# A change to a kernel

A Trainium2 kernel in raw Bass. Each change is traced through the code before it is run; then its result is given, and at the end why.

## The inputs

From the reference program:

~~~python
D_MODEL = 1024
BATCH = 1
SEQ = 512
DEPTH = 1
SSM_WIDTH = 512
SSM_GROUP = 16
SSM_GROUPS = SSM_WIDTH // SSM_GROUP
SSM_STATE = 64
DT_MIN = 0.001
DT_MAX = 0.1
N_HEADS = 8
N_KV_HEADS = 2
HEAD_DIM = 64
Q_PER_KV = N_HEADS // N_KV_HEADS
ATTN_WIDTH = N_HEADS * HEAD_DIM
KV_WIDTH = N_KV_HEADS * HEAD_DIM
WINDOW = 128
BLOCK = 128
SPLITS = (SSM_WIDTH,
          SSM_WIDTH + ATTN_WIDTH,
          SSM_WIDTH + ATTN_WIDTH + KV_WIDTH,
          SSM_WIDTH + ATTN_WIDTH + 2 * KV_WIDTH,
          SSM_WIDTH + ATTN_WIDTH + 2 * KV_WIDTH + D_MODEL)
IN_COLS = SSM_WIDTH + ATTN_WIDTH + 2 * KV_WIDTH + 2 * D_MODEL
N_GROUPS = 4
EXPERTS_PER_GROUP = 4
N_EXPERTS = N_GROUPS * EXPERTS_PER_GROUP
TOP_K = 2
D_EXPERT = 256
EPS = 1e-6
NEG = -1e30
kernel_name = "hybrid_s5_swa_sink_hmoe"
~~~

The reference program's inputs, by name, type and shape:

~~~text
x: float32 [1, 512, 1024]
norm_mix: float32 [1, 1024]
w_in: float32 [1, 1024, 3328]
ssm_lam_re: float32 [1, 32, 64]
ssm_lam_im: float32 [1, 32, 64]
ssm_log_dt: float32 [1, 32]
ssm_b_re: float32 [1, 32, 64, 16]
ssm_b_im: float32 [1, 32, 64, 16]
ssm_c_re: float32 [1, 32, 16, 64]
ssm_c_im: float32 [1, 32, 16, 64]
ssm_d: float32 [1, 512]
w_ssm_glu_val: float32 [1, 512, 1024]
w_ssm_glu_gate: float32 [1, 512, 1024]
q_norm: float32 [1, 64]
k_norm: float32 [1, 64]
attn_sinks: float32 [1, 8]
w_attn_up: float32 [1, 512, 1024]
w_out: float32 [1, 1024, 1024]
norm_ffn: float32 [1, 1024]
w_coarse: float32 [1, 1024, 4]
w_fine: float32 [1, 1024, 16]
w_expert_up: float32 [1, 16, 1024, 512]
w_expert_down: float32 [1, 16, 256, 1024]
~~~

## The kernel

This version passes the check below. Parts that the changes do not touch are left out, as marked.

~~~python
import math
from contextlib import ExitStack
import concourse.bass as bass
from concourse import mybir
F32 = mybir.dt.float32
F32R = mybir.dt.float32r
I32 = mybir.dt.int32
U32 = mybir.dt.uint32
ALU = mybir.AluOpType
ACT = mybir.ActivationFunctionType
AX_X = mybir.AxisListType.X
P = 128
# ... lines 13 to 19 left out
def hybrid_layer(nc, x, norm_mix, w_in, lam_re, lam_im, log_dt, b_re, b_im, c_re, c_im, d_skip,
                 w_glu_val, w_glu_gate, q_norm, k_norm, sinks, w_attn_up, w_out, norm_ffn,
                 w_coarse, w_fine, w_up, w_down, out):
    SEQ, D = x.shape[1], x.shape[2]
    DC = D // P
    TT = SEQ // P
# ... lines 26 to 29 left out
    ST = GROUPS * STATE // P
    SPC = ST // CT_
    SUB = 4
    CH = SEQ // SUB
    TCH = 2 * GCH
    HEADS, HD = sinks.shape[1], q_norm.shape[1]
    KVH = 2
    QPK = HEADS // KVH
    AW = HEADS * HD
    KW = KVH * HD
    NG = w_coarse.shape[2]
    NE = w_fine.shape[2]
    EPG = NE // NG
    DE = w_down.shape[2]
    UP_N = 2 * DE
    CAP = P
    MORE = SEQ // CAP - 1
    EARLY = 2
    NQ = 2 * KVH * QPK // 2
    assert CH == P and TCH * SUB == P and SPC * TCH == P and HD * 2 == P and UP_N == 512
    h2_rows = nc.dram_tensor("h2_rows", [SEQ, D], F32, kind="Internal").ap()
    y_rows = nc.dram_tensor("y_rows", [NE * CAP, D], F32, kind="Internal").ap()
    y_all = nc.dram_tensor("y_all", [NE * SEQ, D], F32, kind="Internal").ap()
    with ExitStack() as ctx:
        def sb(name, shape, dt=F32):
            return ctx.enter_context(nc.sbuf_tensor(name, shape, dt))
        def sem(name):
            return ctx.enter_context(nc.semaphore(name))
        SLOT = DC * 512
        DOWN = 2 * D
# ... lines 60 to 66 stand in the diff
        arenas = [sb("arena_front", [P, n_front]), sb("arena_back", [P, sum(sizes.values()) - n_front])]
        at, off = {}, 0
        for name, n in sizes.items():
            at[name] = off
            off += n
        def part(name, start, size, /, **dims):
            o = at[name] + start
            v = arenas[0][:, o:o + size] if name in front else arenas[1][:, o - n_front:o - n_front + size]
            if dims:
                v = v.rearrange("row (%s) -> row %s" % (" ".join(dims), " ".join(dims)),
                                **{k: d for k, d in list(dims.items())[1:]})
            return v
        def rounded(name, where, start, shape):
            return nc.alloc_sbuf_tensor_at(name, shape, F32R, offset=arena_at + 4 * (at[where] + start))
        raw = [part("raw", s * PIECE, PIECE) for s in range(2)]
        places = [("pair", 0), ("pair", 2 * PIECE), ("ht", 0), ("ht", 2 * PIECE)]
        w_high = [rounded(f"w_high{s}", name, o, [P, PIECE]) for s, (name, o) in enumerate(places)]
        w_low = [rounded(f"w_low{s}", name, o + PIECE, [P, PIECE]) for s, (name, o) in enumerate(places)]
        h_high = rounded("h_high", "ht", 0, [P, DC, SEQ])
# ... lines 86 to 92 stand in the diff
        ffn_gain = part("kt", 0, D)
        x2 = part("uz", 0, SLOT, t=TT, d=D)
        ts_gate = part("gs", 0, SLOT, m=DC, t=SEQ)
        ta_gate = part("ga", 0, SLOT, m=DC, t=SEQ)
        uT = part("uz", 0, CT_ * 512, c=CT_, j=SUB, n=CH)
        zT = part("uz", 0, CT_ * 512, c=CT_, t=SEQ)
        qT = part("qy", 0, 4 * 512, h=4, t=SEQ)
        u4 = part("u4", 0, ST * CH, s=ST, n=CH)
        qk_raw = [part("att", 256 * i, 256, h=4, d=HD) for i in range(2)]
        qk_sq = [part("att", 512 + 256 * i, 256, h=4, d=HD) for i in range(2)]
        qk_nrm = [part("att", 1024 + 256 * i, 256, h=4, d=HD) for i in range(4)]
        v_tok = part("v", 0, TT * KW, t=TT, n=KW)
        kT = part("kt", 0, KVH * SEQ, g=KVH, t=SEQ)
        probs = [part("att", 1024 * i, 1024, h=QPK, k=2 * P) for i in range(2)]
        pT = part("att", 2048, 1024, f=2, h=QPK, q=P)
        def R(i):
            return part("att", i * P, P)[0:ST, :]
        o = 0
        ssm = {}
        for name, n in [("Bre", 512), ("Bim", 512), ("Cre", 512), ("Cim", 512), ("CL", 2 * SPC * (SUB + 1) * TCH), ("toep", 512), ("Ec", 512), ("Es", 512),
                        ("w1T", 1024), ("w1", 1024)] + [(f"t{i}", 512) for i in range(4)] + [("Sre", 512), ("Sim", 512)]:
            ssm[name] = (o, n)
            o += n
        def spart(name, start=0, size=None, /, **dims):
            return part("ssm", ssm[name][0] + start, size or ssm[name][1], **dims)
# ... lines 118 to 122 left out
        Ec, Es = spart("Ec", q=SPC, n=CH), spart("Es", q=SPC, n=CH)
        w1T = spart("w1T", f=2, q=SPC, n=P)
        w1 = spart("w1", f=2, q=SPC, i=SUB, c=TCH)
        tb = [spart(f"t{i}", q=SPC, n=CH) for i in range(4)]
# ... lines 127 to 138 stand in the diff
        ones = sb("ones", [P, P])
        slot_no = sb("slot_no", [P, CAP])
        neg_dist = sb("neg_dist", [P, 2 * P])
# ... lines 142 to 159 left out
        c_exp = part("ga", 0, 1024, f=2, c=CT_, g=2, p=STATE)
# ... lines 161 to 167 left out
        rt = part("att", 0, 12 * TT * NE, f=12, t=TT, e=NE)
        lg = part("att", 768, TT * (NG + NE), t=TT, n=NG + NE)
        rs_ = sb("rs_", [P, 16, TT])
        tg = rounded("tg", "att", 1024, [P, NE, TT, 4])
# ... lines 172 to 176 left out
        gate_all = sb("gate_all", [P, NE])
# ... lines 178 to 182 left out
        pj = [bank("pj0"), bank("pj1")]
        tp = [bank("tp0"), bank("tp1")]
        sc = [bank("sc0"), bank("sc1")]
        mb = [bank("m0"), bank("m1")]
# ... lines 187 to 191 left out
        ring_loaded = [sem(f"ring_loaded{s}") for s in range(4)]
        raw_loaded = [sem("raw_loaded0"), sem("raw_loaded1")]
        high_done, low_done_v, low_done_p = sem("high_done"), sem("low_done_v"), sem("low_done_p")
# ... lines 195 to 201 stand in the diff
        xn_done = sem("xn_done")
        hT_done = sem("hT_done")
        pj_full, tp_full = sem("pj_full"), sem("tp_full")
# ... lines 205 to 225 left out
        route_done, flag_done = sem("route_done"), sem("flag_done")
        dve_chain, act_chain, pool_chain = sem("dve_chain"), sem("act_chain"), sem("pool_chain")
        pick_done, idx_full, idx_done = (sem(n) for n in ("pick_done", "idx_full", "idx_done"))
# ... lines 229 to 234 stand in the diff
        rows_back = [sem(f"rows_back{t}") for t in range(TT)]
        idx_taken = sem("idx_taken")
        gather_turn = sem("gather_turn")
# ... lines 238 to 248 left out
        for i in range(2 * DC + 1):
# ... lines 250 to 255 left out
            if i % 2 == 1:
                tp_order += [("pt", i // 2, f) for f in range(2 if i // 2 >= KVH else 1)]
# ... lines 258 to 264 left out
        G0 = KV0 + 2 * KW
        pieces = [("in", 0), ("in", 256), ("in", KV0), ("in", SSM_W), ("in", SSM_W + 256)] + \
                 [("in", G0 + 256 * i) for i in range(DC)] + [("merge", P * m) for m in range(DC)] + \
                 [("out", 256 * i) for i in range(D // 256)]
        NP = len(pieces)
        P_U, P_QKV, P_G, P_M, P_OUT = 0, 2, 5, 5 + DC, 5 + 2 * DC
        NOUT = NP - P_OUT
        on_pool = [n for n in range(NP) if n == 0 or P_G <= n < P_M]
        on_dve = [n for n in range(NP) if n not in on_pool]
# ... lines 274 to 279 stand in the diff
            if n < P_QKV:
                eng.wait_ge(pj_full, pj_order.index(("u", 2 * n + 1)) + 1)
            elif n < P_G:
# ... lines 283 to 285 left out
            elif n < P_OUT:
                eng.wait_ge(mg_full, 3 * (n - P_M + 1))
            else:
                eng.wait_ge(pj_full, n_pj + NOUT * (TT - 1) + n - P_OUT + 1)
# ... lines 290 to 296 left out
        def split_high(n):
            nc.scalar.wait_ge(raw_loaded[n % 2], piece_loads(n))
            if n >= P_OUT + 2:
                piece_used(nc.scalar, P_OUT - 1)
# ... lines 301 to 303 left out
            nc.scalar.activation(w_high[split_place(n)][:, 0:z], raw[n % 2][:, 0:z], ACT.Copy).then_inc(high_done, 1)
        def split_low(eng, n):
            eng.wait_ge(high_done, n + 1)
            z = piece_size(n)
# ... lines 308 to 313 stand in the diff
            return [w[split_place(n)][:, 0:z].rearrange(pat, **dims) for w in (w_high, w_low)]
        def merge_banks(m):
            return [pj[0], sc[0], mb[0]] if m % 2 == 0 else [pj[1], sc[1], mb[1]]
        def merge_tmp(m):
            return part("att", (m % 2) * 1536, 1536, f=3, t=SEQ)
# ... lines 319 to 323 left out
        def _(sp):
            for t in range(TT):
                sp.dma_start(x_in[:, t, :], x[0, t * P:(t + 1) * P, :]).then_inc(x_loaded[t], 16)
            def load_piece(n):
                kind, c0 = pieces[n]
                if n >= 2:
                    low_ready(sp, n - 2)
                done = raw_loaded[n % 2]
                if kind == "merge":
                    v = raw[n % 2][:, 0:1536].rearrange("p (f k n) -> p f k n", f=3, k=4)
                    for f, w in enumerate((w_glu_gate, w_glu_val, w_attn_up)):
                        sp.dma_start(v[:, f], w[0, :, c0:c0 + P].rearrange("(k p) n -> p k n", p=P)).then_inc(done, 16)
                else:
                    w = w_in if kind == "in" else w_out
                    sp.dma_start(raw[n % 2].rearrange("p (k n) -> p k n", k=DC),
# ... lines 339 to 341 left out
            for f, m in enumerate((b_re, b_im)):
                v = m[0].rearrange("(s g) p h -> g p s h", g=2)
                for gl in range(2):
                    sp.dma_start(b_raw[gl * STATE:(gl + 1) * STATE, f], v[gl]).then_inc(small_loaded, 16)
            for f, m in enumerate((c_re, c_im)):
                sp.dma_start(c_raw[:, f], m[0].rearrange("(c g) h p -> (g h) c p", c=CT_)).then_inc(small_loaded, 16)
            sp.dma_start(d_col[:], d_skip[0].rearrange("(k p) -> p k", p=P)).then_inc(small_loaded, 16)
            for h in range(2):
                sp.dma_start(qg[h * HD:(h + 1) * HD, 0:1], q_norm[0].rearrange("(p o) -> p o", o=1)).then_inc(small_loaded, 16)
                sp.dma_start(qg[h * HD:(h + 1) * HD, 1:2], k_norm[0].rearrange("(p o) -> p o", o=1)).then_inc(small_loaded, 16)
            sp.dma_start(sink[:], sinks[0:1, :].broadcast_to([P, HEADS])).then_inc(small_loaded, 16)
            sp.dma_start(rw[:, :, 0:NG], w_coarse[0].rearrange("(k p) n -> p k n", p=P)).then_inc(small_loaded, 16)
            sp.dma_start(rw[:, :, NG:NG + NE], w_fine[0].rearrange("(k p) n -> p k n", p=P)).then_inc(small_loaded, 16)
            load_piece(2)
            load_piece(3)
            sp.wait_ge(uT_done, CT_)
            for j in range(SUB):
                for q in range(SPC):
                    sp.dma_start(u4[j * TCH:(j + 1) * TCH, q::SPC, :],
                                 uT[q * TCH:(q + 1) * TCH, :, j, :]).then_inc(u4_loaded, 16)
            for n in range(4, NP):
                if n == P_OUT:
                    sp.wait_ge(zy_low, 2)
# ... lines 365 to 371 stand in the diff
                sp.dma_start(ring[e].rearrange("p (k n) -> p k n", k=DC),
                             w_up[0, e].rearrange("(k p) n -> p k n", p=P)).then_inc(ring_loaded[e], 16)
            with sp.Fori(0, NE // 4 - 1) as i:
                for r in range(4):
                    sp.wait_ge(up_full, i * 4 + (r + 1))
                    sp.dma_start(ring[r].rearrange("p (k n) -> p k n", k=DC),
# ... lines 378 to 385 stand in the diff
                with sp.Fori(0, MORE) as j:
                    with sp.Fori(0, NE) as e:
                        sp.wait_ge(o_dn, j * NE + e + 1)
                        sp.dma_start(ring[0].rearrange("p (k n) -> p k n", k=DC),
                                     w_up[0, bass.ds(e, 1)].rearrange("e (k p) n -> p (e k) n", p=P)).then_inc(o_w, 16)
                        sp.dma_start(down[0], w_down[0, bass.ds(e, 1)].rearrange("e (k p) n -> p (e k) n", p=P)).then_inc(o_w, 16)
            for t in range(TT):
                sp.wait_ge(sum_done, t + 1)
                sp.dma_start(out[0, t * P:(t + 1) * P, :], x2[:, t, :]).then_inc(out_stored, 16)
            sp.wait_ge(out_stored, 16 * TT)
            for b in range(2):
                sp.wait_ge(y_stored[b], 8 * NE)
            for t in range(TT):
                sp.wait_ge(h2_stored[t], 16)
        @block.gpsimd
        def _(g):
# ... lines 402 to 436 left out
            def rotations(c):
# ... lines 438 to 445 left out
                while m < CH // 2:
# ... lines 447 to 451 left out
                    g.tensor_tensor(Ec[:, :, 2 * m:2 * m + 1], tq[:, 0], tq[:, 1], ALU.subtract)
# ... lines 453 to 462 left out
                    g.tensor_tensor(Ec[:, :, m + 1:2 * m], tq[:, 0], tq[:, 1], ALU.subtract)
# ... lines 464 to 479 left out
            def gather(e2, e, n_free):
                if n_free is not None:
                    g.wait_ge(xt_full, n_free)
                g.tensor_copy(idx[:, e2:e2 + 1], idx_all[:, bass.ds(e, 1)]).then_inc(idx_taken, 1)
                g.wait_ge(idx_taken, e + 1)
# ... lines 485 to 497 stand in the diff
                        g.indirect_dma_start(gath[2 * t + k], None, rows,
                                             bass.IndirectOffsetOnAxis(dest[:, k, t:t + 1], 0)).then_inc(rows_back[t], 16)
            g.wait_ge(flag_done, 1)
            over = g.value_load(flag[0:1, 0:1], min_val=0, max_val=1)
            with g.If(over > 0):
                with g.Fori(0, MORE * NE) as b:
                    g.wait_ge(o_idx, b + 1)
                    g.sem_inc(gather_turn, 1)
                    g.indirect_dma_start(xg[0], None, h2_rows,
                                         bass.IndirectOffsetOnAxis(idx[:, 0:1], 0)).then_inc(o_gath, 16)
                g.wait_ge(o_st, 16 * MORE * NE)
                for b in range(2):
                    g.wait_ge(y_stored[b], 8 * NE)
                g.dma_start(y_all[0:NE * CAP, :], y_rows).then_inc(o_copy, 16)
                g.wait_ge(o_copy, 16)
                rows_of_tokens(y_all)
            with g.If(over < 1):
                for b in range(2):
                    g.wait_ge(y_stored[b], 8 * NE)
                g.wait_ge(dn_full, NE)
                rows_of_tokens(y_rows)
        @block.scalar
        def _(act):
# ... lines 521 to 523 left out
            act.dma_start(mix_gain, norm_mix[0:1, :].broadcast_to([P, D])).then_inc(mix_gain_loaded, 16)
# ... lines 525 to 528 left out
            act.activation(R(6), R(2), ACT.Exp, scale=float(SUB)).then_inc(prm_act, 1)
# ... lines 530 to 535 left out
            act.activation(R(8), R(9), ACT.Sin, scale=-1.0, bias=halfpi[0:ST, :]).then_inc(prm_act, 1)
            for n in range(2 * TT):
# ... lines 538 to 540 left out
                act.activation(h_high[:, 4 * f:4 * f + 4, t * P:(t + 1) * P], tp[b][:].rearrange("p (k n) -> p k n", k=4),
                               ACT.Copy).then_inc(h_high_done, 1)
                if n in (TT - 1, 2 * TT - 1):
                    split_high(n // TT)
            for c in range(CT_):
                n, b, _ = uses(pj_order, ("u", c))
                act.wait_ge(pj_full, n + 1)
                act.activation(uT[:, c].rearrange("p j n -> p n j"), pj[b][:].rearrange("p (n j) -> p n j", j=SUB),
                               ACT.Copy).then_inc(pj_free[b], 1)
# ... lines 550 to 553 left out
            for j in range(3 * TT):
# ... lines 555 to 559 left out
                act.activation(qk_sq[j % 2][:, 0:W // HD, :], pj[b][:, 0:W], ACT.Square).then_inc(qk_evac, 1)
                if j < TT:
                    act.activation(v_tok[:, j, :], pj[b][:, KW:2 * KW], ACT.Copy).then_inc(v_done, 1)
                act.activation(qk_raw[j % 2][:, 0:W // HD, :], pj[b][:, 0:W], ACT.Copy).then_inc(pj_free[b], 1)
                if j % TT == 0:
                    split_high(P_QKV + 1 + j // TT)
            for i in range(2 * DC + 1):
                if i < 2 * DC:
# ... lines 568 to 570 left out
                    act.activation(dst, pj[b][:], ACT.Tanh, scale=0.5).then_inc(pj_free[b], 1)
# ... lines 572 to 575 left out
                if i % 4 == 0 and i < 2 * DC:
# ... lines 577 to 579 left out
                    for f in range(2):
                        n, b, _ = uses(tp_order, ("w", c, f))
                        act.wait_ge(tp_full, n + 1)
                        act.activation(w1T[:, f], tp[b][:], ACT.Copy).then_inc(tp_free[b], 1)
# ... lines 584 to 598 left out
                if i % 2 == 0 and i >= 2:
# ... lines 600 to 603 left out
                    act.activation(qT[:, 2 * kv:2 * kv + 2, blk * P:(blk + 1) * P],
                                   pj[b][:, 0:2 * P].rearrange("p (h q) -> p h q", h=2), ACT.Copy).then_inc(pj_free[b], 1)
# ... lines 606 to 616 left out
                if i % 2 == 1:
# ... lines 618 to 620 left out
                    for f in range(2 if a >= KVH else 1):
                        n, b, _ = uses(tp_order, ("pt", a, f))
                        act.wait_ge(tp_full, n + 1)
                        act.activation(pT[:, f], tp[b][:], ACT.Copy).then_inc(tp_free[b], 1)
                        act.wait_ge(tp_free[b], uses(tp_order, ("pt", a, f))[2] + 1)
                        act.sem_inc(pT_done, 1)
                if i % 4 == 3:
                    c = i // 4
                    act.wait_ge(y_full, c + 1)
                    act.activation(tb[0], mb[0][:], ACT.Copy).then_inc(y_evac, 1)
                if i % 4 == 0 and i >= 4:
# ... lines 632 to 635 left out
                    act.activation(tb[2], tb[2], ACT.Tanh, scale=GELU_IN).then_inc(z_th, 1)
            act.wait_ge(av_done, NQ)
            piece_used(act, P_M - 1)
            act.activation(h_high[:, 4:8, :], qT, ACT.Copy).then_inc(zy_high, 1)
            act.wait_ge(z_done, CT_)
            act.activation(h_high[:, 0:4, :], zT, ACT.Copy).then_inc(zy_high, 1)
            def merged_high(m):
                act.wait_ge(merged_done, m + 1)
                act.activation(m_high[:, m, :], merge_tmp(m)[:, 1, :], ACT.Copy).then_inc(m_high_done, 1)
            for m in range(DC):
# ... lines 646 to 649 left out
                act.activation(merge_tmp(m)[:, 0, :], merge_banks(m)[0][:], ACT.Tanh, scale=0.25).then_inc(mg_act, 1)
# ... lines 651 to 653 left out
            for n in range(P_OUT + 1, NP):
                split_high(n)
            for t in range(TT):
                act.wait_ge(x2_done, NOUT * (t + 1))
                act.activation(part("att", t % 2 * D, D), x2[:, t, :], ACT.Square, accum_out=ssq[:, TT + t:TT + t + 1]).then_inc(sq_done, 1)
                if t:
                    act.wait_ge(n2_done, t)
# ... lines 661 to 697 stand in the diff
                for b in range(2):
                    act.wait_ge(y_stored[b], 8 * NE)
                with act.Fori(0, MORE) as j:
                    with act.Fori(0, NE) as e:
# ... lines 702 to 708 stand in the diff
                                           scale=gate[:, 0:1]).then_inc(o_y, 1)
                        act.wait_ge(o_y, (j * NE + e + 1) * 2)
                        act.dma_start(y_all[bass.ds((j + 1) * (NE * CAP) + e * CAP, CAP), :], y_out[0]).then_inc(o_st, 16)
                        act.wait_ge(o_st, (j * NE + e + 1) * 16)
        @block.vector
        def _(v):
# ... lines 715 to 727 left out
            def norm2(t):
                v.wait_ge(sq_done, TT + t + 1)
                mean_var(ssq[:, TT + t:TT + t + 1], D)
# ... lines 731 to 811 left out
            v.tensor_copy(prm[:], tp[b][:, 0:7 * ST].rearrange("p (f s) -> p f s", f=7)).then_inc(tp_free[b], 1)
# ... lines 813 to 857 left out
            for f, dst in enumerate((Cre, Cim)):
                n, b, used = uses(tp_order, ("ct", f))
                v.wait_ge(tp_full, n + 1)
                v.tensor_copy(dst, tp[b][:].rearrange("p (s c) -> p s c", c=TCH)).then_inc(tp_free[b], 1)
# ... lines 862 to 927 left out
            def softmax(a):
# ... lines 929 to 932 left out
                if a >= 2:
                    v.wait_ge(tp_full, uses(tp_order, ("pt", a - 2, 1 if (a - 2) >= KVH else 0))[0] + 1)
# ... lines 935 to 947 left out
                tt(st(2), snk, st(0), ALU.subtract).then_inc(m_ready, 1)
# ... lines 949 to 990 left out
            def gelu(c):
# ... lines 992 to 994 left out
                stt(f1, uc, d_col[:, c:c + 1], mb[1][:], ALU.mult, ALU.add).then_inc(yv_done, 1)
# ... lines 996 to 1032 left out
            tt(h_low[:, 4:8, :], qT, h_high[:, 4:8, :].bitcast(F32), ALU.subtract).then_inc(zy_low, 1)
            v.wait_ge(zy_high, 2)
            v.wait_ge(z_done, CT_)
            tt(h_low[:, 0:4, :], zT, h_high[:, 0:4, :].bitcast(F32), ALU.subtract).then_inc(zy_low, 1)
# ... lines 1037 to 1059 left out
            for t in range(TT):
                for p_ in range(NOUT):
                    n = NOUT * t + p_
                    v.wait_ge(pj_full, n_pj + n + 1)
                    xs = x2[:, t, p_ * 256:(p_ + 1) * 256]
                    stt(xs, pj[n % 2][:, 0:256], 0.5, xs, ALU.mult, ALU.add).then_inc(x2_done, 1)
# ... lines 1066 to 1086 left out
            tt(r(0, NG), coarse, bc(col(0), [P, TT, NG]), ALU.subtract).then_inc(r_dve, 1)
# ... lines 1088 to 1103 left out
            tt(s_(6), s_(2), s_(1), ALU.subtract).then_inc(r_dve, 1)
# ... lines 1105 to 1119 left out
            mark(tt(tg[:, :, :, 2], ev(r(8)), tg[:, :, :, 1].bitcast(F32), ALU.subtract))
            settle()
            v.wait_ge(lg_full, TT + 1)
            link(v.tensor_copy(r(10), sc[0][:, 0:TT * NE].rearrange("p (t e) -> p t e", t=TT)))
            link(ts(r(7), r(6), -float(4 * SEQ), float(4 * SEQ), ALU.mult, ALU.add))
            tt(pos[:].rearrange("p e t -> p t e"), r(10), r(7), ALU.add).then_inc(route_done, 1)
            v.wait_ge(route_done, 1)
            for e in range(NE):
                if e >= 2:
                    v.wait_ge(idx_full, e - 1)
                tt(pick[e % 2], bc(slot_no[:].rearrange("p (o n) -> p o n", o=1), [P, TT, CAP]),
                   bc(pos[:, e, :].rearrange("p (t o) -> p t o", o=1), [P, TT, CAP]), ALU.is_equal).then_inc(pick_done, 1)
                if e in (EARLY + 1, NE - 1):
                    k = 0 if e < NE - 1 else 1
                    lo, hi = (0, EARLY) if k == 0 else (EARLY, NE)
                    v.wait_ge(idx_full, hi)
# ... lines 1136 to 1153 stand in the diff
                link(tt(r(9), r(oh), r(10), ALU.mult))
                link(v.tensor_reduce(s_(12), r(9), AX_X, ALU.add))
                link(stt(s_(11), s_(11), float(CAP), s_(12), ALU.mult, ALU.add))
                for j in range(1, MORE + 1):
                    link(ts(s_(13), s_(12), float(j * CAP), float((NE - 1) * CAP), ALU.is_ge, ALU.mult))
                    link(tt(s_(11), s_(11), s_(13), ALU.add))
                link(v.tensor_copy(dest[:, k, :], s_(11)))
# ... lines 1161 to 1173 stand in the diff
                    v.wait_ge(y_stored[b], 8 * NE)
                with v.Fori(0, MORE) as j:
                    ts(pos[:], pos[:], float(-CAP), None, ALU.add).then_inc(o_pos, 1)
                    v.wait_ge(o_pos, j + 1)
                    v.sem_inc(gather_turn, 1)
                    with v.Fori(0, NE) as e:
                        tt(pick[0], bc(slot_no[:].rearrange("p (o n) -> p o n", o=1), [P, TT, CAP]),
                           bc(pos[:, bass.ds(e, 1), :].rearrange("p e (t o) -> p (e t) o", o=1), [P, TT, CAP]),
                           ALU.is_equal).then_inc(o_pick, 1)
                        v.wait_ge(o_idxf, j * NE + e + 1)
                        v.tensor_copy(idx[:, 0:1], sc[0][:, 128:129])
                        v.tensor_reduce(gate[:, 0:1], sc[0][:, 129:131], AX_X, ALU.add).then_inc(o_idx, 1)
                        v.wait_ge(o_xt, j * NE + e + 1)
                        for f in range(2):
                            v.tensor_copy(xgT[0][:, 4 * f:4 * f + 4, :], tp[f][:].rearrange("p (k n) -> p k n", k=4)
                                          ).then_inc(o_xtd, 1)
                        v.wait_ge(o_th, j * NE + e + 1)
                        stt(a1_e[0], th_e[0], 1.0, pj[0][:, 0:DE], ALU.add, ALU.mult).then_inc(o_act, 1)
                        v.wait_ge(o_act, (j * NE + e) * 2 + 1)
                        stt(act_e[0], a1_e[0], 0.5, pj[0][:, DE:UP_N], ALU.mult, ALU.mult).then_inc(o_act, 1)
# ... lines 1194 to 1203 left out
        def _(pe):
# ... lines 1205 to 1217 left out
            def product(dst, terms):
                for i, ((sh, sl), (mh, ml)) in enumerate(terms):
                    pe.matmul(dst, sh, mh, start=i == 0, stop=False)
                    pe.matmul(dst, sh, ml, start=False, stop=False)
                    ins = pe.matmul(dst, sl, mh, start=False, stop=i == len(terms) - 1)
                return ins
# ... lines 1224 to 1226 left out
            both = lambda hl, *ix: tuple(x[(slice(None),) + ix] for x in hl)
# ... lines 1228 to 1258 left out
            for j in range(3 * TT):
# ... lines 1260 to 1264 left out
                product(pj[b][:, 0:256], [(both(h_hl, k, tok), both(w, k, slice(None))) for k in range(DC)]).then_inc(pj_full, 1)
# ... lines 1266 to 1405 left out
            for t in range(TT):
                for p_ in range(NOUT):
                    if t == 0:
                        piece_ready(P_OUT + p_)
                    w = piece_w(P_OUT + p_, k=DC, n=256)
# ... lines 1411 to 1413 left out
                    product(pj[n % 2][:, 0:256], [(both(m_hl, k, slice(t * P, (t + 1) * P)), both(w, k, slice(None))) for k in range(DC)]
# ... lines 1415 to 1424 left out
            pe.matmul(sc[0][:, 0:TT * NE], before[:], flat(6), start=True, stop=False)
            pe.matmul(sc[0][:, 0:TT * NE], ones[:], flat(7), start=False, stop=True).then_inc(lg_full, 1)
            pe.matmul(mb[0][:, 0:NE], ones[:], cnt[:], start=True, stop=True).then_inc(lg_full, 1)
            pe.wait_ge(route_done, 1)
            for e in range(NE):
# ... lines 1430 to 1432 left out
                for t in range(TT):
                    ins = pe.matmul(sc[k][:, c0:c0 + 4], pick[e % 2][:, t, :], tg[:, e, t, :], start=t == 0, stop=t == TT - 1)
                ins.then_inc(idx_full, 1)
            def turn_rows(e4, e, n_rows):
                pe.wait_ge(gathered[e4 % 2], n_rows)
                for f in range(2):
                    if not (isinstance(e, int) and e == 0):
                        pe.wait_ge(xt_done, e * 2 + (f - 1))
# ... lines 1441 to 1454 stand in the diff
                pe.wait_ge(act_done, (e + 1) * 2)
                if not (isinstance(e, int) and e == 0):
                    pe.wait_ge(at_done, e)
# ... lines 1458 to 1474 stand in the diff
                    n4 = (e4 + 1) % 4
# ... lines 1476 to 1482 stand in the diff
                step(e, e, 0, first=e == 0)
            with pe.Fori(0, NE // 4 - 2) as i:
                for r in range(4):
                    step(r, i * 4 + (r + 4), i + 1)
# ... lines 1487 to 1493 stand in the diff
            over = pe.value_load(flag[0:1, 0:1], min_val=0, max_val=1)
            with pe.If(over > 0):
                w = ring[0].rearrange("p (k n) -> p k n", k=DC)
                with pe.Fori(0, MORE) as j:
                    with pe.Fori(0, NE) as e:
                        b = j * NE + e
                        pe.wait_ge(o_pick, b + 1)
                        for t in range(TT):
                            ins = pe.matmul(sc[0][:, 128:132], pick[0][:, t, :],
                                            tg[:, bass.ds(e, 1), t, :].rearrange("p e n -> p (e n)"), start=t == 0, stop=t == TT - 1)
                        ins.then_inc(o_idxf, 1)
                        pe.wait_ge(o_gath, (b + 1) * 16)
                        for k in range(DC):
                            ins = pe.transpose(tp[k // 4][:, (k % 4) * P:(k % 4 + 1) * P], xg[0][:, k * P:(k + 1) * P], ident[:])
# ... lines 1508 to 1510 left out
                        for k in range(DC):
                            ins = pe.matmul(pj[0][:], xgT[0][:, k, :], w[:, k, :], start=k == 0, stop=k == DC - 1)
                        ins.then_inc(o_up, 1)
                        pe.wait_ge(o_act, (b + 1) * 2)
                        for k in range(2):
                            ins = pe.transpose(sc[1][:, k * P:(k + 1) * P], act_e[0][:, k * P:(k + 1) * P], ident[:])
                        ins.then_inc(o_at, 1)
# ... lines 1518 to 1524 stand in the diff
        'w_out', 'norm_ffn', 'w_coarse', 'w_fine', 'w_expert_up', 'w_expert_down']
_OUTS = [((1, 512, 1024), 'float32')]
def kernel(**inputs):
# ... lines 1528 to 1544 left out
~~~

## The check

Each version is built for the chip and then run in the instruction-level simulator with its race detector on. The run must end, and the outputs must be finite and agree with the reference within bounds. A version can fail by a data race, a semaphore race, a deadlock, NaN or inf, wrong values, a read of memory that it has not written, or a refusal by the build. The simulator fills memory that was never written with NaN and refuses most reads of bytes that still belong to an earlier tile. The race detector takes semaphore waits and drains, with what follows from them, as order. Queue order serves between TensorE's matmuls and transposes, except in the row-tile case below; on another engine it does not order a compute instruction's write after an earlier compute instruction's read, whatever the distance. It also counts as data races, when nothing orders them, two engines on one PSUM bank and 32-partition quadrant, reads included; two matmuls from different row tiles of one tiling mode into one bank and quadrant; and two Pool instructions in which different Q7 cores both read or both write the same 16 partitions, the cores being counted from each operand's start partition. A wait on an engine's compute instruction covers its earlier compute instructions. Most reads of SBUF or PSUM bytes last written under another tensor's name are refused, padding included.

## Change 1, to the kernel above

~~~diff
--- before.py
+++ after.py
@@ -60,7 +60,7 @@
         SSM_FLOATS = 2 * 512 + 2 * 512 + 2 * SPC * (SUB + 1) * TCH + 512 + 2 * 512 + 2 * 512 + 2 * 512 + 6 * 512
         PIECE = DC * 256
         sizes = dict(raw=2 * PIECE, pair=4 * PIECE, ht=2 * SLOT, uz=CT_ * 512, qy=4 * 512, gs=SLOT, ga=SLOT, u4=ST * CH,
-                     att=3 * 1024, v=TT * KW, kt=KVH * SEQ, ssm=max(SSM_FLOATS, 4 * DOWN))
+                     att=3 * 1024, v=TT * KW, kt=KVH * SEQ, ssm=max(SSM_FLOATS, 4 * DOWN + 6 * 256))
         arena_at = (nc.sbuf_base + 31) // 32 * 32
         front = ("raw", "pair", "ht")
         n_front = sum(sizes[name] for name in front)
@@ -86,7 +86,10 @@
         h_low = rounded("h_low", "ht", SLOT, [P, DC, SEQ])
         m_high = rounded("m_high", "gs", 0, [P, DC, SEQ])
         m_low = rounded("m_low", "ga", 0, [P, DC, SEQ])
-        down = [part("ssm", s * DOWN, DOWN, k=2, n=D) for s in range(4)]
+        down = [part("ssm", s * DOWN, DOWN, k=2, n=D) for s in range(2)]
+        up_high = [rounded(f"up_high{s}", "gs", s * SLOT, [P, SLOT]) for s in range(2)]
+        down_high = [rounded(f"down_high{s}", "ssm", (2 + s) * DOWN, [P, DOWN]) for s in range(2)]
+        down_low = [rounded(f"down_low{s}", "ssm", s * DOWN, [P, DOWN]) for s in range(2)]
         x_in = part("gs", 0, SLOT, t=TT, d=D)
         xn = part("ga", 0, SLOT, t=TT, d=D)
         mix_gain = part("qy", 0, D)
@@ -127,12 +130,16 @@
         Sre, Sim = spart("Sre", q=SPC, n=CH), spart("Sim", q=SPC, n=CH)
         xg = [part("raw", D * i, D) for i in range(2)]
         xgT = [part("raw", 2 * D + D * i, D, k=DC, n=P) for i in range(2)]
-        y_out = [part("gs", D * i, D) for i in range(2)]
-        th_e = [part("gs", 2048 + 256 * i, 256) for i in range(2)]
-        a1_e = [part("gs", 2560 + 256 * i, 256) for i in range(2)]
-        act_e = [part("gs", 3072 + 256 * i, 256) for i in range(2)]
-        actT = [part("gs", 3584 + 256 * i, 256, k=2, n=P) for i in range(2)]
-        pick = [rounded(f"pick{i}", "u4", 512 * i, [P, TT, CAP])[:] for i in range(2)]
+        xt_high = [rounded("xt_high0", "raw", 2 * D, [P, DC, P]), rounded("xt_high1", "u4", 0, [P, DC, P])]
+        xt_low = [rounded("xt_low0", "raw", 3 * D, [P, DC, P]), rounded("xt_low1", "u4", D, [P, DC, P])]
+        y_out = [part("att", 1280 + D * i, D) for i in range(2)]
+        at_high = [rounded(f"at_high{i}", "att", 1280 + 2 * D + 512 * i, [P, 2, P]) for i in range(2)]
+        at_low = [rounded(f"at_low{i}", "att", 1280 + 2 * D + 512 * i + 256, [P, 2, P]) for i in range(2)]
+        actT = part("att", 1280 + 2 * D, 256, k=2, n=P)
+        th_e = [part("ssm", 4 * DOWN + 256 * i, 256) for i in range(2)]
+        a1_e = [part("ssm", 4 * DOWN + 512 + 256 * i, 256) for i in range(2)]
+        act_e = [part("ssm", 4 * DOWN + 1024 + 256 * i, 256) for i in range(2)]
+        pick = [rounded(f"pick{i}", "att", 1280 + 512 * i, [P, TT, CAP])[:] for i in range(2)]
         gath = [part("pair", D * i, D) for i in range(2 * TT)]
         ident = sb("ident", [P, P])
         before = sb("before", [P, P])
@@ -195,7 +202,7 @@
         h_high_done = sem("h_high_done")
         zy_high, zy_low = sem("zy_high"), sem("zy_low")
         m_high_done, m_low_done = sem("m_high_done"), sem("m_low_done")
-        down_loaded = [sem(f"down_loaded{s}") for s in range(4)]
+        down_loaded = [sem(f"down_loaded{s}") for s in range(2)]
         sq_done = sem("sq_done")
         var_done = sem("var_done")
         rstd_done = sem("rstd_done")
@@ -229,6 +236,9 @@
         gathered = [sem("gathered0"), sem("gathered1")]
         y_stored = [sem("y_stored0"), sem("y_stored1")]
         xt_full, xt_done, up_full, th_done, act_done = (sem(n) for n in ("xt_full", "xt_done", "up_full", "th_done", "act_done"))
+        up_high_done, first_low_done, up_low_done = sem("up_high_done"), sem("first_low_done"), sem("up_low_done")
+        down_high_done, down_low_done = sem("down_high_done"), sem("down_low_done")
+        xt_high_done, at_high_done = sem("xt_high_done"), sem("at_high_done")
         at_full, at_done, dn_full, y_scaled = (sem(n) for n in ("at_full", "at_done", "dn_full", "y_scaled"))
         o_pick, o_idxf, o_idx, o_gath, o_xt, o_xtd, o_up = (sem(n) for n in ("o_pick", "o_idxf", "o_idx", "o_gath", "o_xt", "o_xtd", "o_up"))
         o_th, o_act, o_at, o_atd, o_dn, o_y, o_st, o_w, o_pos, o_copy = (sem(n) for n in ("o_th", "o_act", "o_at", "o_atd", "o_dn", "o_y", "o_st", "o_w", "o_pos", "o_copy"))
@@ -274,6 +284,7 @@
         def split_place(n):
             return n % 2 if n < P_OUT + 2 else 2 + n % 2
         ring = [part(name, o, SLOT) for name, o in (places[split_place(P_OUT + e)] for e in range(4))]
+        up_low = [rounded(f"up_low{e}", *places[split_place(P_OUT + e)], [P, SLOT]) for e in range(4)]
         def piece_size(n):
             return 3 * 512 if pieces[n][0] == "merge" else PIECE
         def piece_used(eng, n):
@@ -308,6 +319,8 @@
             s = split_place(n)
             eng.tensor_tensor(w_low[s][:, 0:z], raw[n % 2][:, 0:z], w_high[s][:, 0:z].bitcast(F32), ALU.subtract
                               ).then_inc(low_done_p if n in on_pool else low_done_v, 1)
+        def half(h):
+            return slice(h * SLOT // 2, (h + 1) * SLOT // 2)
         def piece_w(n, /, **dims):
             z = piece_size(n)
             pat = "p (%s) -> p %s" % (" ".join(dims), " ".join(dims))
@@ -365,7 +378,7 @@
                     sp.dma_start(ffn_gain, norm_ffn[0:1, :].broadcast_to([P, D])).then_inc(ffn_gain_loaded, 16)
                     sp.dma_start(x2[:, :, :], x[0].rearrange("(t p) d -> p t d", p=P)).then_inc(x_again, 16)
                 load_piece(n)
-            for e in range(4):
+            for e in range(2):
                 sp.dma_start(down[e], w_down[0, e].rearrange("(k p) n -> p k n", p=P)).then_inc(down_loaded[e], 16)
             for e in range(4):
                 piece_used(sp, P_OUT + e)
@@ -378,8 +391,11 @@
                                  w_up[0, bass.ds(i * 4 + (r + 4), 1)].rearrange("e (k p) n -> p (e k) n", p=P)
                                  ).then_inc(ring_loaded[r], 16)
                     sp.wait_ge(dn_full, i * 4 + (r + 1))
-                    sp.dma_start(down[r], w_down[0, bass.ds(i * 4 + (r + 4), 1)].rearrange("e (k p) n -> p (e k) n", p=P)
-                                 ).then_inc(down_loaded[r], 16)
+                    sp.dma_start(down[r % 2], w_down[0, bass.ds(i * 4 + (r + 2), 1)].rearrange("e (k p) n -> p (e k) n", p=P)
+                                 ).then_inc(down_loaded[r % 2], 16)
+            for e in range(NE - 4, NE - 2):
+                sp.wait_ge(dn_full, e + 1)
+                sp.dma_start(down[e % 2], w_down[0, e + 2].rearrange("(k p) n -> p k n", p=P)).then_inc(down_loaded[e % 2], 16)
             sp.wait_ge(flag_done, 1)
             over = sp.value_load(flag[0:1, 0:1], min_val=0, max_val=1)
             with sp.If(over > 0):
@@ -485,13 +501,27 @@
                 g.sem_inc(gather_turn, 1)
                 g.indirect_dma_start(xg[e2], None, h2_rows,
                                      bass.IndirectOffsetOnAxis(idx[:, e2:e2 + 1], 0)).then_inc(gathered[e2], 16)
+            for h in range(2):
+                g.wait_ge(up_high_done, h + 1)
+                g.tensor_tensor(up_low[0][:, half(h)], ring[0][:, half(h)], up_high[0][:, half(h)].bitcast(F32), ALU.subtract
+                                ).then_inc(first_low_done, 1)
+            def low_down(e2, e):
+                g.wait_ge(down_high_done, e + 1)
+                g.tensor_tensor(down_low[e2][:], down[e2].rearrange("p k n -> p (k n)"), down_high[e2][:].bitcast(F32), ALU.subtract
+                                ).then_inc(down_low_done, 1)
             g.wait_ge(idx_done, 1)
             gather(0, 0, None)
             gather(1, 1, None)
             g.wait_ge(idx_done, 2)
-            with g.Fori(0, NE // 2 - 1) as i:
+            gather(0, 2, 2)
+            gather(1, 3, 4)
+            low_down(0, 0)
+            with g.Fori(0, NE // 2 - 2) as i:
                 for r in range(2):
-                    gather(r, i * 2 + (r + 2), i * 4 + 2 * (r + 1))
+                    gather(r, i * 2 + (r + 4), i * 4 + 2 * (r + 3))
+                    low_down(1 - r, i * 2 + (r + 1))
+            for e in range(NE - 3, NE):
+                low_down(e % 2, e)
             def rows_of_tokens(rows):
                 for t in range(TT):
                     for k in range(2):
@@ -661,37 +691,68 @@
                     act.dma_start(h2_rows[(t - 1) * P:t * P, :], xg[(t - 1) % 2]).then_inc(h2_stored[t - 1], 16)
             act.wait_ge(n2_done, TT)
             act.dma_start(h2_rows[(TT - 1) * P:, :], xg[(TT - 1) % 2]).then_inc(h2_stored[TT - 1], 16)
+            def high_up(e4, e, rnd, h):
+                if h == 0:
+                    act.wait_ge(ring_loaded[e4], rnd * 16 + 16)
+                    if not (isinstance(e, int) and e < 2):
+                        act.wait_ge(up_full, e - 1)
+                act.activation(up_high[e4 % 2][:, half(h)], ring[e4][:, half(h)], ACT.Copy).then_inc(up_high_done, 1)
+            def high_down(e4, e, rnd):
+                act.wait_ge(down_loaded[e4 % 2], rnd * 32 + (e4 // 2 * 16 + 16))
+                if not (isinstance(e, int) and e < 2):
+                    act.wait_ge(dn_full, e - 1)
+                act.activation(down_high[e4 % 2][:], down[e4 % 2].rearrange("p k n -> p (k n)"), ACT.Copy).then_inc(down_high_done, 1)
+            def high_rows(e4, e):
+                for f in range(2):
+                    act.wait_ge(xt_full, e * 2 + (f + 1))
+                    act.activation(xt_high[e4 % 2][:, 4 * f:4 * f + 4, :], tp[f][:].rearrange("p (k n) -> p k n", k=4),
+                                   ACT.Copy).then_inc(xt_high_done, 1)
+            def high_act(e4, e):
+                act.wait_ge(at_full, e + 1)
+                act.activation(at_high[e4 % 2][:], sc[1][:, 0:2 * P].rearrange("p (k n) -> p k n", k=2), ACT.Copy).then_inc(at_high_done, 1)
+            def rows_out(e4, e, n_store):
+                b = e4 % 2
+                if n_store is not None:
+                    act.wait_ge(y_stored[b], n_store)
+                act.wait_ge(dn_full, e + 1)
+                for h in range(2):
+                    act.activation(y_out[b][:, h * 512:(h + 1) * 512], mb[h][:], ACT.Copy,
+                                   scale=gate_all[:, bass.ds(e, 1)]).then_inc(y_scaled, 1)
+                act.wait_ge(y_scaled, (e + 1) * 2)
+                act.dma_start(y_rows[bass.ds(e * CAP, CAP), :], y_out[b]).then_inc(y_stored[b], 16)
+            def step(r, e, rnd, before=True, two_before=True, last=False):
+                n4, nrnd = (r + 1) % 4, (rnd if r < 3 else rnd + 1)
+                if not last:
+                    high_up(n4, e + 1, nrnd, 0)
+                if two_before:
+                    n_store = None if isinstance(e, int) and e < 4 else rnd * 32 + (r // 2 * 16 - 16)
+                    rows_out((r + 2) % 4, e - 2, n_store)
+                if not last:
+                    high_up(n4, e + 1, nrnd, 1)
+                act.wait_ge(up_full, e + 1)
+                act.activation(th_e[r % 2], pj[r % 2][:, 0:DE], ACT.Tanh, scale=0.5).then_inc(th_done, 1)
+                if before:
+                    high_act((r + 3) % 4, e - 1)
+                if not last:
+                    high_rows(n4, e + 1)
+                high_down(r, e, rnd)
+            high_up(0, 0, 0, 0)
+            high_up(0, 0, 0, 1)
             act.wait_ge(r_dve, 1)
             act.activation(rt[:, 0, :, 0:NG], rt[:, 0, :, 0:NG], ACT.Exp).then_inc(r_act, 1)
             act.wait_ge(r_dve, 2)
             act.activation(rs_[:, 6, :], rs_[:, 6, :], ACT.Exp).then_inc(r_act, 1)
-            def up_part(e4, n):
-                act.wait_ge(up_full, n)
-                b = e4 % 2
-                act.activation(th_e[b], pj[b][:, 0:DE], ACT.Tanh, scale=0.5).then_inc(th_done, 1)
-            def down_part(e4, e, n_at, n_dn, n_store):
-                b = e4 % 2
-                act.wait_ge(at_full, n_at)
-                act.activation(actT[b], sc[1][:, 0:2 * P], ACT.Copy).then_inc(at_done, 1)
-                if n_store is not None:
-                    act.wait_ge(y_stored[b], n_store)
-                act.wait_ge(dn_full, n_dn)
-                for h in range(2):
-                    act.activation(y_out[b][:, h * 512:(h + 1) * 512], mb[h][:], ACT.Copy,
-                                   scale=gate_all[:, bass.ds(e, 1)]).then_inc(y_scaled, 1)
-                act.wait_ge(y_scaled, n_dn * 2)
-                act.dma_start(y_rows[bass.ds(e * CAP, CAP), :], y_out[b]).then_inc(y_stored[b], 16)
-            up_part(0, 1)
-            for e in range(1, 3):
-                up_part(e, e + 1)
-                down_part(e - 1, e - 1, e, e, None)
-            up_part(3, 4)
-            down_part(2, 2, 3, 3, 16)
-            with act.Fori(0, NE // 4 - 1) as i:
+            high_rows(0, 0)
+            for e in range(4):
+                step(e, e, 0, before=e >= 1, two_before=e >= 2)
+            with act.Fori(0, NE // 4 - 2) as i:
                 for r in range(4):
-                    up_part(r, i * 4 + (r + 5))
-                    down_part((r + 3) % 4, i * 4 + (r + 3), i * 4 + (r + 4), i * 4 + (r + 4), (i * 2 + (r + 3) // 2) * 16)
-            down_part(3, NE - 1, NE, NE, 16 * ((NE - 1) // 2))
+                    step(r, i * 4 + (r + 4), i + 1)
+            for e in range(NE - 4, NE):
+                step(e % 4, e, e // 4, last=e == NE - 1)
+            rows_out(2, NE - 2, 8 * NE - 16)
+            high_act(3, NE - 1)
+            rows_out(3, NE - 1, 8 * NE - 16)
             act.wait_ge(flag_done, 1)
             over = act.value_load(flag[0:1, 0:1], min_val=0, max_val=1)
             with act.If(over > 0):
@@ -702,7 +763,7 @@
                         act.wait_ge(o_up, j * NE + e + 1)
                         act.activation(th_e[0], pj[0][:, 0:DE], ACT.Tanh, scale=0.5).then_inc(o_th, 1)
                         act.wait_ge(o_at, j * NE + e + 1)
-                        act.activation(actT[0], sc[1][:, 0:2 * P], ACT.Copy).then_inc(o_atd, 1)
+                        act.activation(actT, sc[1][:, 0:2 * P].rearrange("p (k n) -> p k n", k=2), ACT.Copy).then_inc(o_atd, 1)
                         act.wait_ge(o_dn, j * NE + e + 2)
                         for h in range(2):
                             act.activation(y_out[0][:, h * 512:(h + 1) * 512], mb[h][:], ACT.Copy,
@@ -1136,18 +1197,37 @@
                     got = sc[k][:, 128:128 + 4 * (hi - lo)].rearrange("p (e n) -> p e n", n=4)
                     v.tensor_copy(idx_all[:, lo:hi], got[:, :, 0])
                     v.tensor_reduce(gate_all[:, lo:hi], got[:, :, 1:3], AX_X, ALU.add).then_inc(idx_done, 1)
-            def rows_turned(e4, n):
+            def low_rows(e4, e):
                 for f in range(2):
-                    v.wait_ge(xt_full, n * 2 + (f - 1))
-                    v.tensor_copy(xgT[e4 % 2][:, 4 * f:4 * f + 4, :], tp[f][:].rearrange("p (k n) -> p k n", k=4)
-                                  ).then_inc(xt_done, 1)
-            def swiglu(e4, n):
+                    v.wait_ge(xt_high_done, e * 2 + (f + 1))
+                    fs = (slice(None), slice(4 * f, 4 * f + 4), slice(None))
+                    tt(xt_low[e4 % 2][fs], tp[f][:].rearrange("p (k n) -> p k n", k=4), xt_high[e4 % 2][fs].bitcast(F32),
+                       ALU.subtract).then_inc(xt_done, 1)
+            def low_up(e4, e, h):
+                v.wait_ge(up_high_done, e * 2 + (h + 1))
+                tt(up_low[e4][:, half(h)], ring[e4][:, half(h)], up_high[e4 % 2][:, half(h)].bitcast(F32), ALU.subtract
+                   ).then_inc(up_low_done, 1)
+            def low_act(e4, e):
+                v.wait_ge(at_high_done, e + 1)
+                tt(at_low[e4 % 2][:], sc[1][:, 0:2 * P].rearrange("p (k n) -> p k n", k=2), at_high[e4 % 2][:].bitcast(F32),
+                   ALU.subtract).then_inc(at_done, 1)
+            def swiglu(e4, e):
                 b = e4 % 2
-                v.wait_ge(th_done, n)
+                v.wait_ge(th_done, e + 1)
                 stt(a1_e[b], th_e[b], 1.0, pj[b][:, 0:DE], ALU.add, ALU.mult).then_inc(act_done, 1)
-                v.wait_ge(act_done, n * 2 - 1)
+                v.wait_ge(act_done, e * 2 + 1)
                 stt(act_e[b], a1_e[b], 0.5, pj[b][:, DE:UP_N], ALU.mult, ALU.mult).then_inc(act_done, 1)
-            rows_turned(0, 1)
+            def step(r, e, before=True, last=False):
+                n4 = (r + 1) % 4
+                if not last:
+                    low_up(n4, e + 1, 0)
+                swiglu(r, e)
+                if before:
+                    low_act((r + 3) % 4, e - 1)
+                if not last:
+                    low_rows(n4, e + 1)
+                    low_up(n4, e + 1, 1)
+            low_rows(0, 0)
             for k, oh in enumerate((3, 5)):
                 link(tt(r(8), r(oh), bc(e_no[:].rearrange("p (o n) -> p o n", o=1), [P, TT, NE]), ALU.mult))
                 link(v.tensor_reduce(s_(11), r(8), AX_X, ALU.add))
@@ -1161,13 +1241,14 @@
             v.wait_ge(lg_full, TT + 2)
             link(v.tensor_reduce(flag_f[:], mb[0][:, 0:NE], AX_X, ALU.max))
             v.tensor_scalar(flag[0:1, 0:1], flag_f[0:1, 0:1], float(CAP), None, ALU.is_gt).then_inc(flag_done, 1)
-            with v.Fori(0, NE // 2 - 1) as i:
-                for r_ in range(2):
-                    swiglu(r_, i * 2 + (r_ + 1))
-                    rows_turned(1 - r_, i * 2 + (r_ + 2))
-            swiglu(0, NE - 1)
-            rows_turned(1, NE)
-            swiglu(1, NE)
+            for e in range(4):
+                step(e, e, before=e >= 1)
+            with v.Fori(0, NE // 4 - 2) as i:
+                for r_ in range(4):
+                    step(r_, i * 4 + (r_ + 4))
+            for e in range(NE - 4, NE):
+                step(e % 4, e, last=e == NE - 1)
+            low_act(3, NE - 1)
             over = v.value_load(flag[0:1, 0:1], min_val=0, max_val=1)
             with v.If(over > 0):
                 for b in range(2):
@@ -1441,14 +1522,21 @@
                     for k in range(4):
                         ins = pe.transpose(tp[f][:, k * P:(k + 1) * P], xg[e4 % 2][:, (4 * f + k) * P:(4 * f + k + 1) * P], ident[:])
                     ins.then_inc(xt_full, 1)
-            def up(e4, e, n_loaded):
-                pe.wait_ge(ring_loaded[e4], n_loaded)
+            def up(e4, e):
                 pe.wait_ge(xt_done, (e + 1) * 2)
                 if not (isinstance(e, int) and e < 2):
                     pe.wait_ge(act_done, e * 2 - 2)
-                w = ring[e4].rearrange("p (k n) -> p k n", k=DC)
-                for k in range(DC):
-                    ins = pe.matmul(pj[e4 % 2][:], xgT[e4 % 2][:, k, :], w[:, k, :], start=k == 0, stop=k == DC - 1)
+                w = [x[:].rearrange("p (k n) -> p k n", k=DC) for x in (up_high[e4 % 2], up_low[e4])]
+                for h in range(2):
+                    if isinstance(e, int) and e == 0:
+                        pe.wait_ge(first_low_done, h + 1)
+                    else:
+                        pe.wait_ge(up_low_done, e * 2 + (h - 1))
+                    for k in range(h * DC // 2, (h + 1) * DC // 2):
+                        xs, ws = both((xt_high[e4 % 2], xt_low[e4 % 2]), k), both(w, k)
+                        pe.matmul(pj[e4 % 2][:], xs[0], ws[0], start=k == 0, stop=False)
+                        pe.matmul(pj[e4 % 2][:], xs[0], ws[1], start=False, stop=False)
+                        ins = pe.matmul(pj[e4 % 2][:], xs[1], ws[0], start=False, stop=k == DC - 1)
                 ins.then_inc(up_full, 1)
             def turn_act(n4, e):
                 e4 = (n4 + 3) % 4
@@ -1458,17 +1546,18 @@
                 for k in range(2):
                     ins = pe.transpose(sc[1][:, k * P:(k + 1) * P], act_e[e4 % 2][:, k * P:(k + 1) * P], ident[:])
                 ins.then_inc(at_full, 1)
-            def down_(e4, e, n_loaded):
+            def down_(e4, e):
                 pe.wait_ge(at_done, e + 1)
-                pe.wait_ge(down_loaded[e4], n_loaded)
+                pe.wait_ge(down_low_done, e + 1)
                 if not (isinstance(e, int) and e == 0):
                     pe.wait_ge(y_scaled, e * 2)
+                w = [x[:].rearrange("p (k n) -> p k n", k=2) for x in (down_high[e4 % 2], down_low[e4 % 2])]
                 for h in range(2):
-                    for k in range(2):
-                        ins = pe.matmul(mb[h][:], actT[e4 % 2][:, k, :], down[e4][:, k, h * 512:(h + 1) * 512], start=k == 0, stop=k == 1)
+                    ins = product(mb[h][:], [(both((at_high[e4 % 2], at_low[e4 % 2]), k), both(w, k, slice(h * 512, (h + 1) * 512)))
+                                             for k in range(2)])
                 ins.then_inc(dn_full, 1)
             def step(e4, e, rnd, first=False, last=False):
-                up(e4, e, rnd * 16 + 16)
+                up(e4, e)
                 if not first:
                     turn_act(e4, e - 1)
                 if not last:
@@ -1476,7 +1565,7 @@
                     turn_rows(n4, e + 1, (rnd if e4 < 3 else rnd + 1) * 32 + (16 * (n4 // 2) + 16))
                 if not first:
                     p4 = (e4 + 3) % 4
-                    down_(p4, e - 1, (rnd if e4 else rnd - 1) * 16 + 16)
+                    down_(p4, e - 1)
             pe.wait_ge(idx_done, 2)
             turn_rows(0, 0, 16)
             for e in range(4):
@@ -1487,7 +1576,7 @@
             for e in range(NE - 4, NE):
                 step(e % 4, e, e // 4, last=e == NE - 1)
             turn_act(0, NE - 1)
-            down_(3, NE - 1, 16 * (NE // 4))
+            down_(3, NE - 1)
             pe.wait_ge(dn_full, NE)
             pe.sem_inc(o_dn, 1)
             pe.wait_ge(flag_done, 1)
@@ -1518,7 +1607,7 @@
                         pe.wait_ge(o_atd, b + 1)
                         for h in range(2):
                             for k in range(2):
-                                ins = pe.matmul(mb[h][:], actT[0][:, k, :], down[0][:, k, h * 512:(h + 1) * 512], start=k == 0, stop=k == 1)
+                                ins = pe.matmul(mb[h][:], actT[:, k, :], down[0][:, k, h * 512:(h + 1) * 512], start=k == 0, stop=k == 1)
                         ins.then_inc(o_dn, 1)
 _INS = ['x', 'norm_mix', 'w_in', 'ssm_lam_re', 'ssm_lam_im', 'ssm_log_dt', 'ssm_b_re', 'ssm_b_im', 'ssm_c_re',
         'ssm_c_im', 'ssm_d', 'w_ssm_glu_val', 'w_ssm_glu_gate', 'q_norm', 'k_norm', 'attn_sinks', 'w_attn_up',
~~~

### Trace

1. Hunks in order.
- `sizes`: ssm becomes `max(SSM_FLOATS, 4*DOWN + 6*256)`.
- Views: `down` has 2 slots. `up_high` lies over gs/ga, `down_high` in ssm slots 2 and 3, `down_low` over `down`. `xt_*` lie in raw and u4. `y_out`, `at_*`, `actT`, `pick` lie from att+1280 on. `th_e/a1_e/act_e` go to the ssm tail.
- Semaphores: two `down_loaded`, seven new names.
- `up_low` lies over `ring`; `half` is new.
- SP: two-slot down reloads. Pool: `first_low_done`, `low_down`, deeper gathers.
- ACT and DVE: expert loops rewritten. PE: three-product `up` and `down_`.
- Overflow branch: `actT` is a single view.

2. Sizes. SSM_FLOATS = 1024+1024+1280+512+1024+1024+1024+3072 = 9984 floats; 4*2048+1536 = 9728. The arena does not grow. The last `act_e` ends at 9728, inside ssm.

3. att is 3072 floats, followed by v (512) and kt (1024). `pick` covers 1280..2304, `y_out` 1280..3328, `at_*` 3328..4352, so the last two spill into v and kt. These stay inside arena_back. `rt` ends at 768, `lg` at 848, and `tg` covers 1024..1280, so none is hit. kt holds `ffn_gain`, needed by the second norm; `at_low` is written only after `at_high_done`, downstream of `act_done`, `n2_done` and routing. `v_tok` and `kT` were last used before `av_done`. The Square scratch reaches att 2048, but `norm2` waits `sq_done` before DVE writes `pick`.

4. Does `y_out[0]` overwrite `pick` too early on the main path? Its first write follows `dn_full` 1. PE starts the experts after `idx_done` 2, which follows `idx_full` NE, so every pick read is over.

5. `up_high` over gs/ga holds `m_high`/`m_low` until the out projection ends. ACT's first `high_up` follows `act.wait_ge(n2_done, TT)`, and the last norm needs all of `x2_done`, hence the last `pj_full`. Where the router keeps its transposed rows is left out; the m operands still being live for later tiles argues against gs/ga.

6. Ring and in-place lows. `ring[0]` is pair+4096 and `up_low0` the same bytes. ACT reads half h, DVE waits `up_high_done` e*2+h+1 and writes `up_low` under its own name, and PE reads that name. SP reloads after `up_full`, so DMA rewrites the arena name before the next ring read. Expert 0 is Pool's, counted by `first_low_done` 1 and 2. DVE begins at expert 1, so PE's `up_low_done` e*2+h-1 gives 1 and 2 for e=1 and 30 for e=15, h=1. `up_high` reuse for e waits `up_full` e-1, meaning e-2 consumed; that `up` had itself waited for DVE's read (Pool's for expert 0).

7. Down slots. SP loads 0 and 1, the loop loads i*4+r+2 = 2..13, then 14 and 15. `high_down` waits rnd*32+e4//2*16+16: e=0 16, e=2 32, e=7 64, e=15 128. Each equals 16*(e//2+1). Overwriting `down_high` waits `dn_full` e-1. `low_down` is in place after ACT's read, and PE waits `down_low_done` e+1 before SP can see `dn_full`. Pool order: low 0; loop 1..12; tail 13, 14, 15.

8. Gathers: e=2 waits `xt_full` 2, e=3 waits 4, e=4 waits 6, e=15 (i=5, r=1) waits 28. Each equals 2*(e-1), the rows of e-2 turned.
Could Pool's order deadlock? `low_down(e)` follows gather e+3, which needs `turn_rows(e+1)` in PE step e; `down_(e)` is in step e+1. Gather e+1, needed in PE step e, lies behind `low_down(e-3)`, whose high half ACT finished in step e-3. No cycle forms.

9. ACT/DVE/PE cycle, step 5. ACT: `high_up(6)` waits `up_full` 5, then `rows_out(3)` waits `dn_full` 4, produced in PE step 4. That needs `at_done` 4 (DVE step 4), `down_low_done` 4 and `y_scaled` 6 (ACT step 4), all earlier. PE `up(5)` needs both DVE halves of 5 from DVE step 4. DVE step 5 takes `up_high` half 0, `th_done` 6, `at_high_done` 5 and the turned rows, in the order ACT produces them. PE turns act 4 and rows 6 before down 4, so nothing waits backward.

10. First and last trips. ACT issues both halves of `high_up(0)` before the router exps, needing only `ring_loaded[0]`; Pool's first lows follow and gate no routing seen. `high_rows(0,0)` needs `idx_done` 2, given before DVE's `low_rows(0,0)`. At the end `rows_out(14)` needs `dn_full` 15, after `low_act(14)` in DVE step 15. Then PE turns 15, ACT copies it, DVE's trailing `low_act(3, 15)` gives `at_done` 16, and `down_(15)` finds `y_scaled` 30.

11. Reuse of stores and temporaries. `rows_out(e-2)` waits 16*(e//2-1): e=4 gives 16, e=7 32, e=15 96. The last two wait 112, seven stores each. `at_high` for e-1 is overwritten after `dn_full` e-1, past expert e-3. `th_e` for e follows `up(e)`, which waited `act_done` 2e-2. `act_e` for e follows `up_full` e+1, issued after the transpose of e-2; waiting on a PE instruction covers that earlier one.

12. PSUM. ACT then DVE read each tp bank, ordered by `xt_high_done`; PE's next write waits `xt_done`, set by the later reader. sc[1] uses `at_high_done` and `at_done` likewise. pj alternates and waits `act_done`; mb waits `y_scaled`. The Trainium skill makes different engines on one bank and quadrant a collision, reads included; these waits separate them. `flag_f` reads mb[0] before DVE's `low_act(0)`, which gates its first overwrite.

13. Operands. The low subtractions take one PSUM and one SBUF input, as the Trainium skill allows for VectorE; Pool's touch SBUF only. Both sides of every new matmul are F32R, with shapes [128,128] by [128,512]. `start` opens at k=0 only. xt_high1/xt_low1 fill u4's 2048 floats exactly.

14. Overflow: `pick[0]` and `y_out[0]` now share att+1280. In the printed lines DVE writes the next `pick[0]` after `o_act`, while ACT writes `y_out[0]` after `o_dn`. No printed wait orders them, so that branch looks like a data race; omitted lines 1194-1203 could matter. It runs only if `cnt` summed over the partitions exceeds 128 for an expert. There are 512*2/16 = 64 rows per expert on average, so random routing rarely reaches 129. Input skew is not printed.

15. Weighing. Main-path counts and reuse close. The riskiest new access is `up_low` written over `ring`, closed by `up_high_done` before it and `up_full` before reload. The residual doubt is the overflow alias, for which no printed wait was found; the average load makes that branch unlikely. The forecast is a pass.

Verdict before the run: it passes the check (chance of passing: 80 in 100).

### Result

The version passed the check.

## Why change 1 passed

A near version failed with a data race:

~~~text
RaceCondition: Single-core race (core 0)
WRITE(arena_back) without proper synchronization with prior op READ(arena_back) that updates y_stored0 to 16, but this WRITE only waited on y_stored0 >= 0. The prior op is SDMA packets on HWDGE queue of Activation (qActDynamicHW) engines 0,1,2,3,4,5,6,7,8,9,10,11,12,13,14,15 (#8 on engine 0).
Prior Instruction I-1572 : ACT DMACopy wait:S[y_scaled]>=2 out=[dt.float32@y_rows_set:[[1024, 128], [1, 1024]]] in=[dt.float32@arena_back_set+15616:[[28928, 128], [1, 1024]]] queue=qActDynamicHW mode=Copy oob_is_err=True cce_op=AluOpType.bypass single_packet=False ant_dge_precooked=True  update:S[y_stored0]+=16
[cut]
~~~

From that version to this one:

~~~diff
--- before.py
+++ after.py
@@ -726,5 +726,5 @@
                     high_up(n4, e + 1, nrnd, 0)
                 if two_before:
-                    n_store = None if isinstance(e, int) and e < 4 else rnd * 32 + (r // 2 * 16 - 32)
+                    n_store = None if isinstance(e, int) and e < 4 else rnd * 32 + (r // 2 * 16 - 16)
                     rows_out((r + 2) % 4, e - 2, n_store)
                 if not last:
~~~

The place that the near version breaks is the reuse of the two `y_out` slots. ACT writes `y_out[b]`, a DMA stores it, and two experts later ACT writes the same bytes. The code orders the pair with `act.wait_ge(y_stored[b], n_store)`, where `n_store` is `rnd * 32 + (r // 2 * 16 - 16)`.

In step 4, `rows_out(2)` reuses slot 0 and waits 32+0-16 = 16, the store of expert 0. Step 7 waits 32, for experts 1 and 3. Step 15 waits 96, for the six odd experts 1 to 11. The tail waits `8 * NE - 16` = 112, seven stores.

The near version had -32, so step 4 waited 0. Its message says the later write "only waited on y_stored0 >= 0" while a store that "updates y_stored0 to 16" could still be reading. That store waits `y_scaled` 2, so it is expert 0's. Offset 15616 is 14336 (uz, qy, gs, ga, u4) plus 1280, the start of `y_out[0]`. The printed part of the message does not name the writer; it is likely the ACT copy in `rows_out(2)`.

The rule comes from the message and the code: a DMA's read is known to be over once its semaphore has the full count. The Trainium skill agrees that only the full 16 shows completion.

The other main-path reuses checked, such as `up_low` over `ring`, carry their own waits.

On a chip. No chip run of this version is shown, and a pass in the simulator leaves that open.

The trace in hindsight. Step 11 decided it: 16, 32, 96 and 112 recount correctly. The near version lowers the first three by 16, and its run stops at the first; the 112 is the same in both versions. Step 15 named `up_low` over `ring` as the riskiest access; its waits do hold.

Step 7 is false in "waits rnd*32+e//2*16+16": the code has `e4 // 2`, and the quoted form would give 96 for e=7. The 64 listed there is right.

Step 13 is false in "The low subtractions take one PSUM and one SBUF input" for one of VectorE's three: `low_rows` and `low_act` do, but `low_up` reads `ring[e4]` and `up_high[e4 % 2]`, both in SBUF.

Step 14's suspected fault rests on `pick[0]` and `y_out[0]` sharing att+1280 in the overflow branch, and that sharing stands in the passing version. Whether left-out lines order the pair is not shown, and the pass does not show whether that branch ran. The 64-row average there is exact; that no expert gets more than 128 rows is a guess about the inputs. Step 5 also rested on left-out lines for the router's operands; the passing run bears it out.

To carry over. When a rewrite delays a double-buffered store by a step, recompute the semaphore count for the first reuse of each slot, a middle one and the last, and check that it equals 16 times the stores already issued from that slot.
